# A change to a kernel

A Trainium2 kernel in raw Bass for eight cores. Each change is traced through the code before it is run; then its result is given, and at the end why.

## The reference

~~~python
import math
import jax, jax.numpy as jnp
from jax import lax
import numpy as np
D_MODEL = 1024
BATCH = 4
SEQ = 8192
DEPTH = 1
HEAD_DIM = 64
ATTN_HEADS = 8
KV_HEADS = 2
Q_PER_KV = ATTN_HEADS // KV_HEADS
WINDOW = 128
BLOCK = 128
ATTN_WIDTH = ATTN_HEADS * HEAD_DIM
KV_WIDTH = KV_HEADS * HEAD_DIM
POOL_WINDOWS = (2, 4, 8, 16)
POOL_GROUPS = len(POOL_WINDOWS)
POOL_WIDTH = D_MODEL - ATTN_WIDTH
POOL_GROUP_DIM = POOL_WIDTH // POOL_GROUPS
MIX_WIDTH = ATTN_WIDTH + POOL_WIDTH
IN_WIDTH = ATTN_WIDTH + 2 * KV_WIDTH + POOL_WIDTH
D_FF = ((8 * D_MODEL // 3 + 127) // 128) * 128
N_MOD = 9
ALPHA = (2.0 * DEPTH) ** 0.25
BETA = (8.0 * DEPTH) ** -0.25
LN_EPS = 1e-5
NEG_INF = -1e30
kernel_name = "hybrid_swa_sink_pool_macaron_deepnorm_adaln"
def _ln_stats(x):
    xf = x.astype(jnp.float32)
    mu = jnp.mean(xf, axis=-1, keepdims=True)
    var = jnp.mean(jnp.square(xf - mu), axis=-1, keepdims=True)
    return (xf - mu) * lax.rsqrt(var + LN_EPS)
def layer_norm(x, g, b):
    y = _ln_stats(x) * g.astype(jnp.float32) + b.astype(jnp.float32)
    return y.astype(x.dtype)
def modulate(x, shift, scale):
    y = _ln_stats(x) * (1.0 + scale[:, None, :].astype(jnp.float32)) + shift[:, None, :].astype(jnp.float32)
    return y.astype(x.dtype)
def swiglu(h, w_gate, w_up, w_down):
    return (jax.nn.silu(h @ w_gate) * (h @ w_up)) @ w_down
def sliding_window_sink_attention(q, k, v, sinks):
    b, s = q.shape[0], q.shape[1]
    nb = s // BLOCK
    qb = q.reshape(b, nb, BLOCK, KV_HEADS, Q_PER_KV, HEAD_DIM)
    kb = k.reshape(b, nb, BLOCK, KV_HEADS, HEAD_DIM)
    vb = v.reshape(b, nb, BLOCK, KV_HEADS, HEAD_DIM)
    pad = ((0, 0), (1, 0), (0, 0), (0, 0), (0, 0))
    kcat = jnp.concatenate([jnp.pad(kb, pad)[:, :-1], kb], axis=2)
    vcat = jnp.concatenate([jnp.pad(vb, pad)[:, :-1], vb], axis=2)
    scores = jnp.einsum('bnqkgd,bnjkd->bnkgqj', qb, kcat).astype(jnp.float32) * (HEAD_DIM ** -0.5)
    qpos = jnp.arange(BLOCK)[:, None] + BLOCK
    kpos = jnp.arange(2 * BLOCK)[None, :]
    rel = qpos - kpos
    band = (rel >= 0) & (rel < WINDOW)
    blk = jnp.arange(nb)[:, None, None]
    valid = band[None] & ((blk > 0) | (kpos >= BLOCK)[None])
    scores = jnp.where(valid[None, :, None, None], scores, NEG_INF)
    sink = sinks.astype(jnp.float32).reshape(1, 1, KV_HEADS, Q_PER_KV, 1, 1)
    m = jnp.maximum(jnp.max(scores, axis=-1, keepdims=True), sink)
    p = jnp.exp(scores - m)
    probs = p / (jnp.sum(p, axis=-1, keepdims=True) + jnp.exp(sink - m))
    out = jnp.einsum('bnkgqj,bnjkd->bnqkgd', probs.astype(v.dtype), vcat)
    return out.reshape(b, s, ATTN_WIDTH)
def multiscale_pool(p, w_mix, ch_scale):
    b, s, _ = p.shape
    pf = p.astype(jnp.float32)
    cs = jnp.pad(jnp.cumsum(pf, axis=1), ((0, 0), (1, 0), (0, 0)))
    t = jnp.arange(s)
    pooled = []
    for g, w in enumerate(POOL_WINDOWS):
        sl = slice(g * POOL_GROUP_DIM, (g + 1) * POOL_GROUP_DIM)
        csg = cs[:, :, sl]
        lo = jnp.take(csg, jnp.maximum(t + 1 - w, 0), axis=1)
        cnt = jnp.minimum(t + 1, w).astype(jnp.float32)[None, :, None]
        pooled.append((csg[:, 1:] - lo) / cnt - pf[:, :, sl])
    pooled = jnp.stack(pooled, axis=2).astype(p.dtype)
    mixed = jnp.einsum('bsgc,gcd->bsgd', pooled, w_mix)
    return mixed.reshape(b, s, POOL_WIDTH) * ch_scale
def token_mix(h, w_in, sinks, pool_w_mix, pool_scale, w_out):
    b, s, _ = h.shape
    proj = h @ w_in
    q = proj[..., :ATTN_WIDTH].reshape(b, s, ATTN_HEADS, HEAD_DIM)
    k = proj[..., ATTN_WIDTH:ATTN_WIDTH + KV_WIDTH].reshape(b, s, KV_HEADS, HEAD_DIM)
    v = proj[..., ATTN_WIDTH + KV_WIDTH:ATTN_WIDTH + 2 * KV_WIDTH].reshape(b, s, KV_HEADS, HEAD_DIM)
    pin = proj[..., ATTN_WIDTH + 2 * KV_WIDTH:]
    a = sliding_window_sink_attention(q, k, v, sinks)
    m = multiscale_pool(pin, pool_w_mix, pool_scale)
    return jnp.concatenate([a, m], axis=-1) @ w_out
def setup_inputs(seed: int = 0) -> dict:
    key = jax.random.key(seed)
    ks = jax.random.split(key, 24)
    L, D, F = DEPTH, D_MODEL, D_FF
    nrm = lambda k, shape, s: jax.random.normal(k, shape, jnp.float32) * s
    col_scale = jnp.concatenate([
        jnp.ones((ATTN_WIDTH + KV_WIDTH,), jnp.float32),
        jnp.full((KV_WIDTH + POOL_WIDTH,), BETA, jnp.float32)])
    return {
        "x": nrm(ks[0], (BATCH, SEQ, D), 1.0),
        "c": nrm(ks[1], (BATCH, D), 1.0),
        "w_ada": nrm(ks[2], (L, D, N_MOD * D), 0.5 * D ** -0.5),
        "b_ada": nrm(ks[3], (L, N_MOD * D), 0.02),
        "ffn1_w_gate": nrm(ks[4], (L, D, F), D ** -0.5),
        "ffn1_w_up": nrm(ks[5], (L, D, F), BETA * D ** -0.5),
        "ffn1_w_down": nrm(ks[6], (L, F, D), BETA * F ** -0.5),
        "ln1_g": 1.0 + nrm(ks[7], (L, D), 0.02),
        "ln1_b": nrm(ks[8], (L, D), 0.02),
        "w_in": nrm(ks[9], (L, D, IN_WIDTH), D ** -0.5) * col_scale,
        "attn_sinks": nrm(ks[10], (L, ATTN_HEADS), 0.5),
        "pool_w_mix": nrm(ks[11], (L, POOL_GROUPS, POOL_GROUP_DIM, POOL_GROUP_DIM), POOL_GROUP_DIM ** -0.5),
        "pool_scale": 1.0 + nrm(ks[12], (L, POOL_WIDTH), 0.1),
        "w_out": nrm(ks[13], (L, MIX_WIDTH, D), BETA * MIX_WIDTH ** -0.5),
        "ln2_g": 1.0 + nrm(ks[14], (L, D), 0.02),
        "ln2_b": nrm(ks[15], (L, D), 0.02),
        "ffn2_w_gate": nrm(ks[16], (L, D, F), D ** -0.5),
        "ffn2_w_up": nrm(ks[17], (L, D, F), BETA * D ** -0.5),
        "ffn2_w_down": nrm(ks[18], (L, F, D), BETA * F ** -0.5),
        "ln3_g": 1.0 + nrm(ks[19], (L, D), 0.02),
        "ln3_b": nrm(ks[20], (L, D), 0.02),
    }
def reference(x, c, w_ada, b_ada, ffn1_w_gate, ffn1_w_up, ffn1_w_down, ln1_g, ln1_b,
              w_in, attn_sinks, pool_w_mix, pool_scale, w_out, ln2_g, ln2_b,
              ffn2_w_gate, ffn2_w_up, ffn2_w_down, ln3_g, ln3_b):
    b = x.shape[0]
    for l in range(DEPTH):
        mod = (jax.nn.silu(c) @ w_ada[l] + b_ada[l]).reshape(b, N_MOD, D_MODEL)
        sh1, sc1, g1 = mod[:, 0], mod[:, 1], mod[:, 2]
        sh2, sc2, g2 = mod[:, 3], mod[:, 4], mod[:, 5]
        sh3, sc3, g3 = mod[:, 6], mod[:, 7], mod[:, 8]
        h = modulate(x, sh1, sc1)
        y = swiglu(h, ffn1_w_gate[l], ffn1_w_up[l], ffn1_w_down[l])
        x = layer_norm(ALPHA * x + 0.5 * g1[:, None, :] * y, ln1_g[l], ln1_b[l])
        h = modulate(x, sh2, sc2)
        y = token_mix(h, w_in[l], attn_sinks[l], pool_w_mix[l], pool_scale[l], w_out[l])
        x = layer_norm(ALPHA * x + g2[:, None, :] * y, ln2_g[l], ln2_b[l])
        h = modulate(x, sh3, sc3)
        y = swiglu(h, ffn2_w_gate[l], ffn2_w_up[l], ffn2_w_down[l])
        x = layer_norm(ALPHA * x + 0.5 * g3[:, None, :] * y, ln3_g[l], ln3_b[l])
    return x
~~~

## The kernel

This version passes the check below. Parts that the changes do not touch are left out, as marked.

~~~python
import numpy as np
import ml_dtypes
from collections import deque
from contextlib import ExitStack
import concourse.bass as bass
import concourse.mybir as mybir
from concourse.bass_utils import run_bass_kernel_spmd
F32 = mybir.dt.float32
BF16 = mybir.dt.bfloat16
ALU = mybir.AluOpType
AF = mybir.ActivationFunctionType
D = 1024
FF = 2816
NFC = 22
SEQ = 8192
NOWN = 32
NBLK = 33
TOK_OWN = 4096
ALPHA = 2.0 ** 0.25
LN_EPS = 1e-5
EPS_POST = LN_EPS / (ALPHA * ALPHA)
POOL_WINDOWS = (2, 4, 8, 16)
ENG = ("pe", "act", "dve", "pool", "sp")
PG = 2048
NPAGE = 33
GSC = (0.5 / ALPHA, 1.0 / ALPHA, 0.5 / ALPHA)
class Buf:
    def __init__(self, name):
        self.name = name
        self.last_w = None
        self.readers = {}
        self.overlaps = []
def tie(a, b):
    a.overlaps.append(b)
    b.overlaps.append(a)
class Prog:
    def __init__(self, nc, es):
        self.nc = nc
        self.es = es
        self.sems = {e: es.enter_context(nc.semaphore("s_" + e)) for e in ENG}
        self.cnt = {e: 0 for e in ENG}
        self.dcnt = {}
        self.q = {e: [] for e in ENG}
        self.waited = {e: {} for e in ENG}
    def sem(self, name):
        self.sems[name] = self.es.enter_context(self.nc.semaphore(name))
        self.dcnt[name] = 0
        return name
    def op(self, eng, fn, reads=(), writes=(), dma=None, waits=()):
        need = {}
        def add(ev):
            if ev is not None and need.get(ev[0], 0) < ev[1]:
                need[ev[0]] = ev[1]
        for b in reads:
            add(b.last_w)
        for b in writes:
            for o in [b] + b.overlaps:
                add(o.last_w)
                for ev in o.readers.items():
                    add(ev)
        for ev in waits:
            add(ev)
        wl = []
        for k, v in need.items():
            if k == eng == "pe":
                continue
            if self.waited[eng].get(k, 0) >= v:
                continue
            self.waited[eng][k] = v
            wl.append((k, v))
        if dma is not None:
            self.dcnt[dma] += 16
            ev = (dma, self.dcnt[dma])
        else:
            self.cnt[eng] += 1
            ev = (eng, self.cnt[eng])
        self.q[eng].append((wl, fn, ev))
        for b in reads:
            if b.readers.get(ev[0], 0) < ev[1]:
                b.readers[ev[0]] = ev[1]
        for b in writes:
            b.last_w = ev
            b.readers = {}
        return ev
    def flush(self, block):
        qs, sems = self.q, self.sems
        def mk(eng):
            def body(e):
                for wl, fn, ev in qs[eng]:
                    for k, v in wl:
                        e.wait_ge(sems[k], v)
                    fn(e).then_inc(sems[ev[0]], 1 if ev[0] in ENG else 16)
            return body
        block.tensor(mk("pe"))
# ... lines 95 to 99 left out
    def __init__(self, P, name, tiles):
        self.t = tiles
        self.B = [Buf(f"{name}{i}") for i in range(len(tiles))]
        self.ld = [P.sem(f"l_{name}{i}") for i in range(len(tiles))]
        self.st = [P.sem(f"t_{name}{i}") for i in range(len(tiles))]
        self.free = deque(range(len(tiles)))
class Banks:
    def __init__(self):
        self.busy = [False] * 8
        self.stamp = [0] * 8
        self.clock = 0
        self.B = [Buf(f"ps{i}") for i in range(8)]
    def get(self, n):
        best = None
        for b in range(8):
            if self.busy[b] or (n == 2 and (b % 2 or self.busy[b + 1])):
                continue
            key = max(self.stamp[b:b + n])
            if n == 1 and not self.busy[b ^ 1]:
                key += 4
            if best is None or key < best[0]:
                best = (key, b)
        b = best[1]
        for i in range(b, b + n):
            self.busy[i] = True
        return b
    def free(self, b, n):
        self.clock += 1
        for i in range(b, b + n):
            self.busy[i] = False
            self.stamp[i] = self.clock
def build_program():
    nc = bass.Bass("TRN2", target_bir_lowering=False)
    def din(name, shape, dt=F32):
        return nc.dram_tensor(name, list(shape), dt, kind="ExternalInput").ap()
    x_c = din("x_c", [NBLK, 128, D])
    c_row = din("c_row", [1, D])
    adaT = din("adaT", [72, 128, D])
    bcol_d = din("bcol", [128, 72])
# ... lines 139 to 145 left out
    small_d = din("small", [128, 9])
    ident_d = din("ident", [128, 128], BF16)
    masks_d = din("masks", [128, 3 * 128], BF16)
    amat_d = din("amat", [128, 12 * 128], BF16)
    out_c = nc.dram_tensor("out_c", [NOWN, 128, D], F32, kind="ExternalOutput").ap()
    scr_x1 = nc.dram_tensor("scr_x1", [NBLK, 128, D], F32).ap()
    scr_x2 = nc.dram_tensor("scr_x2", [NOWN, 128, D], F32).ap()
    scr_n = [nc.dram_tensor(f"scr_n{i}", [NBLK, 128, D], BF16).ap() for i in range(3)]
    scr_g = [nc.dram_tensor(f"scr_g{i}", [1, D], F32).ap() for i in range(3)]
    with ExitStack() as es:
        P = Prog(nc, es)
        def sb(name, shape, dt=F32):
            return es.enter_context(nc.sbuf_tensor("t_" + name, list(shape), dt))
        W = sb("W", [128, NPAGE * PG], BF16)
        aTt = sb("aT", [128, NFC * 512], BF16)
        hT = sb("hT", [128, 8, 512], BF16)
# ... lines 162 to 167 left out
        crow = sb("crow", [128, D])
        ident = sb("ident", [128, 128], BF16)
        ones = sb("ones", [128, 64], BF16)
        msc = sb("msc", [128, 9, 8])
        bcol = sb("bcol", [128, 9, 8])
        small = sb("small", [128, 9])
# ... lines 174 to 181 left out
        ps = es.enter_context(nc.psum_tensor("ps", [128, 8, 512], F32))
        aT = aTt[:].rearrange("p (f n) -> p f n", n=512)
        n_t = [nn[:, i * D:(i + 1) * D] for i in range(3)]
        B_page = [Buf(f"pg{i}") for i in range(NPAGE)]
# ... lines 186 to 195 left out
        B_crow, s_crow = Buf("crow"), P.sem("d_crow")
        B_const, s_const = Buf("const"), P.sem("d_const")
        B_msc = [Buf(f"msc{r}") for r in range(9)]
# ... lines 199 to 204 left out
        bk = Banks()
        def bp(b, n=1):
            return bk.B[b:b + n]
        def pair(b):
            return ps[:, b:b + 2, :].rearrange("p a n -> p (a n)")
# ... lines 210 to 213 left out
        LNP = [(lng0, B_lng, s_lng, lnb0, B_lnb, s_lnb), (crow, B_crow, s_crow, gate, B_gate, s_gate),
               (lng0, B_lng, s_lng, lnb0, B_lnb, s_lnb)]
        AO = 5120
# ... lines 217 to 228 left out
        def region(name, lo, hi):
            b = Buf(name)
            for f in range(NFC):
                if f * 512 < hi and lo < (f + 1) * 512:
                    tie(b, B_aT[f])
            return b
        def inpage(name, *pages):
            b = Buf(name)
            for p in pages:
                tie(b, B_page[p])
            return b
# ... lines 240 to 261 left out
        H = [hT[:], aTt[:, 0:4096].rearrange("p (k n) -> p k n", n=512), n_t[2].rearrange("p (k n) -> p k n", n=128)]
        B_H = [[Buf(f"hT{i}") for i in range(8)], [region(f"hB{i}", i * 512, (i + 1) * 512) for i in range(8)], [nr.B[2]] * 8]
        s_H = [[P.sem(f"d_h{i}{q}") for q in range(2)] for i in range(3)]
        lanes = {"post": deque(), "pre": deque(), "w": deque()}
        def tick(n=1):
            for _ in range(n):
                for q in lanes.values():
                    while q:
                        try:
                            next(q[0])
                            break
                        except StopIteration:
                            q.popleft()
        def finish_lane(*names):
            while any(lanes[k] for k in names):
                tick()
        def take(ring):
            while not ring.free:
                tick()
            return ring.free.popleft()
        def gtake(ring):
            while not ring.free:
                yield
            return ring.free.popleft()
        ctr = {"sg": 0, "pre": 0, "post": 0}
        def nxt(k, n):
            v = ctr[k] % n
            ctr[k] += 1
            return v
        def stat_slot(lane):
            return nxt(lane, 4) + (4 if lane == "pre" else 0)
        def load(dst, src, buf, sem, eng="sp", reads=(), waits=()):
            return P.op(eng, lambda e: e.dma_start(out=dst, in_=src), reads=reads, writes=[buf], dma=sem, waits=waits)
        def load_ln(i, both=(0, 1)):
            g, Bg, sg_, b, Bb, sb_ = LNP[i]
            if 0 in both:
                load(g[:], lng_d[i].partition_broadcast(128), Bg, sg_)
            if 1 in both:
                load(b[:], lnb_d[i].partition_broadcast(128), Bb, sb_)
        def gu_page(f, fc):
            return fc if f == 0 else (11 + fc if fc < 8 else 14 + fc if fc < 19 else fc)
        def dn_page(f, fc):
            return 22 + fc // 2 if f == 0 else fc // 2
        def dn_off(f, fc):
            return (22 * PG if f == 0 else 0) + fc * D
        def cast_gu(f, fc, waits=()):
            p = gu_page(f, fc)
            P.op("pool", lambda e: e.dma_start(out=W[:, p * PG:(p + 1) * PG], in_=wgu_d[f][fc]), writes=[B_page[p]],
                 dma=s_page[p], waits=waits)
        def cast_dn(f, i):
            p = dn_page(f, 2 * i)
            P.op("pool", lambda e: e.dma_start(out=W[:, p * PG:(p + 1) * PG].rearrange("p (c n) -> p c n", n=D),
                                               in_=wdn_d[f][2 * i:2 * i + 2].rearrange("c p n -> p c n")),
                 writes=[B_page[p]], dma=s_page[p])
        def xs_load(src, B_src, waits=()):
            k = yield from gtake(xs)
            load(xs_t[k][:], src, xs.B[k], xs.ld[k], reads=[B_src], waits=waits)
            return k
        def dot(v, Bs, j):
            r, kk = divmod(j, 8)
            P.op("dve", lambda e: e.scalar_tensor_tensor(out=v, in0=v, scalar=1.0, in1=crow[:], op0=ALU.mult,
                                                         op1=ALU.mult, accum_out=msc[:, r, kk:kk + 1]),
                 reads=Bs + [B_crow], writes=Bs + [B_msc[r]])
            if kk == 7:
                mod_bias(r)
        def gate_out(i):
            r = 3 * i + 2
            P.op("dve", lambda e: e.tensor_scalar_mul(out=gsq[:, 0:8], in0=msc[:, r, :], scalar1=GSC[i]),
                 reads=[B_msc[r]], writes=[B_gsq])
            P.op("dve", lambda e: e.transpose(out=gsT[:], in_=gsq[:]), reads=[B_gsq], writes=[B_gsT])
            to = scr_g[i].rearrange("o (k q j) -> (o k) q j", q=4, j=32)
            for q in range(4):
                ev = P.op("sp", lambda e, q=q: e.dma_start(out=to[:, q, :], in_=gsT[32 * q:32 * q + 8, :]), reads=[B_gsT], dma=s_scg)
            B_scg[i].last_w = ev
        def mod_bias(r):
            if r % 3 == 2:
                P.op("dve", lambda e: e.tensor_tensor(out=msc[:, r, :], in0=msc[:, r, :], in1=bcol[:, r, :], op=ALU.add),
                     reads=[B_const, B_msc[r]], writes=[B_msc[r]])
                gate_out(r // 3)
            else:
                P.op("dve", lambda e: e.scalar_tensor_tensor(out=msc[:, r, :], in0=msc[:, r, :], scalar=float(r % 3),
                                                             in1=bcol[:, r, :], op0=ALU.add, op1=ALU.add),
                     reads=[B_const, B_msc[r]], writes=[B_msc[r]])
        def staged(items, use, ahead=2, rest=0, waits=()):
            pend = deque()
            for i, (src, B_src) in enumerate(items):
                k = yield from xs_load(src, B_src, waits if i == 0 else ())
                pend.append((k, i))
                yield
# ... lines 351 to 360 left out
        def mods(lo, hi, ahead, rest=0):
            def use(k, i):
                dot(xs_t[k][:], [xs.B[k]], lo + i)
                xs.free.append(k)
            yield from staged([(adaT[j], B_none) for j in range(lo, hi)], use, ahead, rest)
        def load_gate(i, dst, buf, sem):
            load(dst, scr_g[i].partition_broadcast(128), buf, sem, reads=[B_scg[i]])
        def fold_out():
# ... lines 369 to 379 left out
            def use(k, c):
# ... lines 381 to 383 left out
                else:
                    b = bk.get(2)
                    def mm(e):
                        for h in range(2):
                            ins = e.matmul(ps[:, b + h, :], lhsT=xs_t[kw][:, c * 128:(c + 1) * 128],
                                           rhs=xs_t[k][:, h * 512:(h + 1) * 512], start=True, stop=True)
                        return ins
# ... lines 391 to 399 left out
            yield from staged([(w_out_d[(c + 4) % 8], B_none) for c in range(8)], use, 1)
        def stats(src, B_src, s):
            for h in range(2):
                P.op("dve", lambda e, h=h: e.bn_stats(out=stt[:, s, h, :], in_=src[:, h * 512:(h + 1) * 512]), reads=[B_src], writes=[B_st[s]])
        def finish_stats(s, eps):
            P.op("dve", lambda e: e.bn_aggr(out=mv[:, s, :], in_=stt[:, s, :, :].rearrange("p a s -> p (a s)")), reads=[B_st[s]], writes=[B_st[s]])
            P.op("dve", lambda e: e.tensor_scalar_add(out=rs[:, s, 0:1], in0=mv[:, s, 1:2], scalar1=eps), reads=[B_st[s]], writes=[B_st[s]])
            P.op("pool", lambda e: e.tensor_tensor(out=rs[:, s, 1:2], in0=rs[:, s, 0:1], in1=mhalf[:], op=ALU.pow),
                 reads=[B_st[s], B_ones], writes=[B_rs[s]])
        def normalize(dst, B_dst, src, B_src, s):
            P.op("dve", lambda e: e.tensor_scalar(out=dst, in0=src, scalar1=mv[:, s, 0:1], scalar2=rs[:, s, 1:2], op0=ALU.subtract, op1=ALU.mult),
                 reads=[B_src, B_st[s], B_rs[s]], writes=[B_dst])
        def store(dst, B_dst, ring, k, eng="pool"):
            P.op(eng, lambda e: e.dma_start(out=dst, in_=ring.t[k] if ring is nr else ring.t[k][:]), reads=[ring.B[k]], writes=[B_dst],
                 dma=(ring.st if eng == "pool" else s_na)[k])
        def load_hT(a, blks, hb, rows=None):
            nb = len(blks)
            src = scr_n[a][blks[0]:blks[0] + nb].rearrange("b p d -> (b p) d")
            for q in range(2):
                P.op("sp", lambda e, q=q: e.dma_start_transpose(out=H[hb][:, 4 * q:4 * q + 4, 0:nb * 128], in_=src[:, q * 512:(q + 1) * 512]),
                     reads=[B_n[a][b] for b in blks], writes=B_H[hb][4 * q:4 * q + 4], dma=s_H[hb][q])
        def modulate(mi, hb, nb, engs):
            for kc in range(8):
                sc, sh = msc[:, 3 * mi + 1, kc:kc + 1], msc[:, 3 * mi, kc:kc + 1]
                v = H[hb][:, kc, 0:nb * 128]
                rd = [B_H[hb][kc], B_msc[3 * mi], B_msc[3 * mi + 1]]
                if engs[kc] == "d":
                    P.op("dve", lambda e, v=v, sc=sc, sh=sh: e.tensor_scalar(out=v, in0=v, scalar1=sc, scalar2=sh, op0=ALU.mult, op1=ALU.add),
                         reads=rd, writes=[B_H[hb][kc]])
                else:
                    P.op("act", lambda e, v=v, sc=sc, sh=sh: e.activation(out=v, in_=v, func=AF.Identity, scale=sc, bias=sh),
                         reads=rd, writes=[B_H[hb][kc]])
        def pre_gen(f, blks, done, waits=()):
            a = 2 * f
            pend, stq = deque(), deque()
            def use(k, i):
                s = stat_slot("pre")
                stats(xs_t[k], xs.B[k], s)
                finish_stats(s, LN_EPS)
                pend.append((k, s, blks[i]))
            def norm():
                k, s, blk = pend.popleft()
                kn = yield from gtake(nr)
                normalize(n_t[kn], nr.B[kn], xs_t[k][:], xs.B[k], s)
                xs.free.append(k)
                yield
                yield
                store(scr_n[a][blk], B_n[a][blk], nr, kn, "act")
                nr.free.append(kn)
                done.append(blk)
            src = [(x_c[b], B_none) if f == 0 else (scr_x2[b], B_x2[b]) for b in blks]
            for _ in staged(src, use, 1, waits=waits):
                yield
                if pend:
                    yield from norm()
            while pend:
                yield from norm()
        outs = []
        def post_gen(f, k, blk):
# ... lines 459 to 477 left out
            stats(r, B, s2)
            yield
            finish_stats(s2, LN_EPS)
            kn = yield from gtake(nr)
            yield
            normalize(n_t[kn], nr.B[kn], r[:], B, s2)
            store(scr_n[1][blk], B_n[1][blk], nr, kn)
            xs.free.append(k)
            nr.free.append(kn)
        def gateup(f, fc, T, split=False):
            b = bk.get(2)
            pg = gu_page(f, fc)
            def mm(e, kcs=range(8)):
                for kc in kcs:
                    for gu in range(2):
                        o = pg * PG + gu * 1024 + kc * 128
                        ins = e.matmul(ps[:, b + gu, 0:T], lhsT=W[:, o:o + 128], rhs=hT[:, kc, 0:T], start=(kc == 0), stop=(kc == 7))
                return ins
            def mg(e):
                for gu in range(2):
                    for kc in range(8):
                        o = pg * PG + gu * 1024 + kc * 128
                        ins = e.matmul(ps[:, b + gu, 0:T], lhsT=W[:, o:o + 128], rhs=hT[:, kc, 0:T], start=(kc == 0), stop=(kc == 7))
                return ins
            if split:
                for kc in range(8):
                    P.op("pe", lambda e, kc=kc: mm(e, [kc]), reads=[B_page[pg], B_H[0][kc]], writes=bp(b, 2))
            else:
                P.op("pe", mg, reads=[B_page[pg]] + B_H[0], writes=bp(b, 2))
            i = nxt("sg", 2)
            P.op("act", lambda e: e.activation(out=sgt[:, i, 0:T], in_=ps[:, b, 0:T], func=AF.Silu), reads=bp(b), writes=[B_sg[i]])
            P.op("dve", lambda e: e.tensor_tensor(out=aT[:, fc, 0:T], in0=ps[:, b + 1, 0:T], in1=sgt[:, i, 0:T], op=ALU.mult),
                 reads=bp(b + 1) + [B_sg[i]], writes=[B_aT[fc]])
            bk.free(b, 2)
        def down_mm(f, b, h, bank, lo, hi):
            def mm(e):
                for fc in range(lo, hi):
                    o = dn_off(f, fc) + h * 512
                    ins = e.matmul(ps[:, bank, :], lhsT=aT[:, fc, b * 128:(b + 1) * 128], rhs=W[:, o:o + 512],
                                   start=(fc == 0), stop=(fc == NFC - 1))
                return ins
            P.op("pe", mm, reads=B_aT[lo:hi] + [B_page[p] for p in sorted({dn_page(f, fc) for fc in range(lo, hi)})], writes=bp(bank))
        def fetch(f, b):
            src, B_src = (x_c, [B_none] * NBLK) if f == 0 else (scr_x2, B_x2)
            k = take(xs)
            load(xs_t[k][:], src[b], xs.B[k], xs.ld[k], reads=[B_src[b]])
            return k
        def gated(bank, h):
            P.op("dve", lambda e: e.tensor_tensor(out=ps[:, bank, :], in0=ps[:, bank, :], in1=gate[:, h * 512:(h + 1) * 512], op=ALU.mult),
                 reads=bp(bank) + [B_gate], writes=bp(bank))
        def residual(f, k, bank, blk):
            P.op("dve", lambda e: e.tensor_tensor(out=xs_t[k][:], in0=pair(bank), in1=xs_t[k][:], op=ALU.add),
                 reads=bp(bank, 2) + [xs.B[k]], writes=[xs.B[k]])
            bk.free(bank, 2)
            lanes["post"].append(post_gen(f, k, blk))
        def ffn(f, tiles, g_hook, d_hook, fc0=0):
            for t, blks in enumerate(tiles):
                nb = len(blks)
                last = t + 1 == len(tiles)
                first = f == 0 and t == 0
                ready = []
                for fc in range(fc0 if t == 0 else 0, NFC):
                    gateup(f, fc, nb * 128, first and fc == 0)
                    if fc == (10 if first else max(5, fc0)) and not last:
                        lanes["pre"].append(pre_gen(f, tiles[t + 1], ready, [(s_page[13], 16)] if first else ()))
                    g_hook(t, fc)
                    tick(2)
                if first:
                    finish_lane("pre")
                    load_hT(0, tiles[1], 0)
                    modulate(0, 0, 4, "aaaaaaaa")
                    bs = [bk.get(2) for _ in range(4)]
                    for i in range(NFC // 2):
                        for b in range(4):
                            for h in range(2):
                                down_mm(0, b, h, bs[b] + h, 2 * i, 2 * i + 2)
                    ys = []
                    for b in range(4):
                        k = take(xs)
                        P.op("act", lambda e, k=k, b=b: e.activation(out=xs_t[k][:], in_=pair(bs[b]), func=AF.Copy), reads=bp(bs[b], 2),
                             writes=[xs.B[k]])
                        bk.free(bs[b], 2)
                        ys.append(k)
                    lanes["w"].append(first_gate(ys, blks))
                    continue
                if not last:
                    while len(ready) < len(tiles[t + 1]):
                        tick()
                xk = [fetch(f, blks[0])]
                for b in range(nb):
                    bank = bk.get(2)
                    if b == 0:
                        down_mm(f, b, 0, bank, 0, 20)
                        down_mm(f, b, 0, bank, 20, NFC)
                    else:
                        down_mm(f, b, 0, bank, 0, NFC)
                    if b + 1 < nb:
                        xk.append(fetch(f, blks[b + 1]))
                    if b == 0 and not last:
                        load_hT(2 * f, tiles[t + 1], 0)
                        modulate(2 * f, 0, len(tiles[t + 1]), "aaaaaaaa")
                    gated(bank, 0)
                    tick()
                    if last:
                        d_hook(b, 0)
                    down_mm(f, b, 1, bank + 1, 0, NFC)
                    gated(bank + 1, 1)
                    if last and f == 0 and b == nb - 1:
                        load_ln(1, (1,))
                    residual(f, xk[b], bank, blks[b])
                    if last:
                        d_hook(b, 1)
                    tick(2)
        def proj_qk(hb, blks, c):
            T = len(blks) * 128
            b = bk.get(1)
            def mm(e):
                for kc in range(8):
                    ins = e.matmul(ps[:, b, 0:T], lhsT=win_v[:, kc, c * 128:(c + 1) * 128], rhs=H[hb][:, kc, 0:T], start=(kc == 0), stop=(kc == 7))
                return ins
# ... lines 598 to 606 left out
        def proj_v(hb, j, b):
            p0 = bk.get(2)
            def mm(e):
                for kc in range(8):
                    l = H[hb][:, kc, j * 128:(j + 1) * 128]
                    for h in range(2):
                        ins = e.matmul(ps[:, p0 + h, 0:320], lhsT=l, rhs=win_v[:, kc, 640 + h * 320:960 + h * 320], start=(kc == 0), stop=(kc == 7))
                return ins
# ... lines 615 to 620 left out
        def e_slot(n):
            return n % 2 + (2 if n < 2 else 0)
        def scores(n):
            gb, iE = n + 1, e_slot(n)
            qb = (n // 4) % 2
            for jj in range(2):
                sl = (gb - 2 + jj) % 8
                b = bk.get(2)
                def mm(e, sl=sl, b=b):
                    for kv in range(2):
                        ins = e.matmul(ps[:, b + kv, :].rearrange("p (c q) -> p c q", c=4), lhsT=kT[kv * 64:(kv + 1) * 64, sl, :],
                                       rhs=qT[qb][kv * 64:(kv + 1) * 64, :, (n % 4) * 128:(n % 4 + 1) * 128], start=True, stop=True)
                    return ins
                P.op("pe", mm, reads=[B_kT[sl], B_qT[qb]], writes=bp(b, 2))
                P.op("act", lambda e, jj=jj, b=b: e.activation(out=E_v[iE][:, jj, :, :], in_=ps[:, b:b + 2, :], func=AF.Exp, scale=0.125),
                     reads=bp(b, 2), writes=[B_Ej[iE][jj]])
                bk.free(b, 2)
                mi = 0 if jj else (2 if n == 0 else 1)
                ev = E_v[iE][:, jj, :, :].rearrange("p k (c q) -> p (k c) q", q=128)
                P.op("dve", lambda e, ev=ev, mi=mi: e.tensor_tensor(out=ev, in0=ev, in1=masks[:, mi, :].unsqueeze(1).to_broadcast([128, 8, 128]),
                                                                    op=ALU.mult), reads=[B_Ej[iE][jj], B_am], writes=[B_Ej[iE][jj]])
        def attend(n, between=None):
            gb, iE, iA = n + 1, e_slot(n), n % 2
            sp_, sc_ = (gb - 1) % 6, gb % 6
            b = bk.get(2)
            def mm(e):
                for jj in range(2):
                    for kv in range(2):
                        ins = e.matmul(ps[kv * 64:(kv + 1) * 64, b + 1, :], lhsT=ones[:], rhs=E_v[iE][:, jj, kv, :],
                                       start=(jj == 0), stop=(jj == 1))
                return ins
            def mo(e):
                for jj, sl in ((0, sp_), (1, sc_)):
                    for kv in range(2):
                        ins = e.matmul(ps[kv * 64:(kv + 1) * 64, b, :], lhsT=vp[:, sl, kv * 64:(kv + 1) * 64], rhs=E_v[iE][:, jj, kv, :],
                                       start=(jj == 0), stop=(jj == 1))
                return ins
# ... lines 658 to 661 left out
            def mmp(e):
                for g in range(4):
                    e.matmul(ps[:, b2, g * 128:(g + 1) * 128], lhsT=vp[:, sp_, 128 + g * 128:256 + g * 128], rhs=amat[:, g, :], start=True, stop=False)
                    ins = e.matmul(ps[:, b2, g * 128:(g + 1) * 128], lhsT=vp[:, sc_, 128 + g * 128:256 + g * 128], rhs=amat[:, a0 + g, :],
                                   start=False, stop=True)
                return ins
# ... lines 668 to 681 left out
        def mix_stats(k):
            s = stat_slot("post")
            stats(xs_t[k], xs.B[k], s)
            finish_stats(s, EPS_POST)
            return s
        def mix_norm(k, s, n):
            r, B = xs_t[k], xs.B[k]
            lg, Bg, _, lb, Bb, _ = LNP[1]
            P.op("dve", lambda e: e.scalar_tensor_tensor(out=r[:], in0=r[:], scalar=mv[:, s, 0:1], in1=lg[:], op0=ALU.subtract, op1=ALU.mult),
                 reads=[B, B_st[s], Bg], writes=[B])
            P.op("act", lambda e: e.activation(out=r[:], in_=r[:], func=AF.Copy, scale=rs[:, s, 1:2]), reads=[B, B_rs[s]], writes=[B])
            P.op("pool", lambda e: e.tensor_tensor(out=r[:], in0=r[:], in1=lb[:], op=ALU.add), reads=[B, Bb], writes=[B])
            store(scr_x2[n], B_x2[n], xs, k)
            xs.free.append(k)
        def mix_out(n, k):
            iA = n % 2
            b = bk.get(2)
            def mm(e):
                for h in range(2):
                    for c in range(8):
                        l = attn_v[iA][:, c, :] if c < 4 else pool_v[iA][:, c - 4, :]
                        ins = e.matmul(ps[:, b + h, :], lhsT=l, rhs=wo_v[:, c, h * 512:(h + 1) * 512], start=(c == 0), stop=(c == 7))
                return ins
            P.op("pe", mm, reads=[B_attn[iA], B_pool[iA]] + B_page[5:9], writes=bp(b, 2))
            P.op("dve", lambda e: e.tensor_tensor(out=xs_t[k][:], in0=pair(b), in1=xs_t[k][:], op=ALU.add),
                 reads=bp(b, 2) + [xs.B[k]], writes=[xs.B[k]])
            bk.free(b, 2)
        tiles0 = [[4 * t + i for i in range(4)] for t in range(6)] + [[24 + 3 * t + i for i in range(3)] for t in range(3)]
        tiles1 = [[4 * t + i for i in range(4)] for t in range(8)]
        load(crow[:], c_row.partition_broadcast(128), B_crow, s_crow)
        for i in range(4):
            load(x0_v[i], x_c[i], B_x0[i], s_x0[i])
        for dst, src in ((bcol[:].rearrange("p r k -> p (r k)"), bcol_d), (ident[:], ident_d), (small[:], small_d)):
            ev = P.op("act", lambda e, dst=dst, src=src: e.dma_start(out=dst, in_=src), dma=s_const)
        B_const.last_w = ev
        P.op("act", lambda e: e.activation(out=crow[:], in_=crow[:], func=AF.Silu), reads=[B_crow], writes=[B_crow])
        P.op("dve", lambda e: e.memset(ones[:], 1.0), writes=[B_ones])
        P.op("dve", lambda e: e.memset(mhalf[:], -0.5), writes=[B_ones])
        P.op("dve", lambda e: e.memset(gsq[:], 0.0), writes=[B_gsq])
        stage = [W[:, (17 + j) * PG:(18 + j) * PG].bitcast(F32) for j in range(16)]
        s_ada = [P.sem(f"d_ada{j}") for j in range(16)]
        ada_ev = []
        for j in range(16):
            ada_ev.append(load(stage[j], adaT[j], B_page[17 + j], s_ada[j]))
        kns0 = [(n_t[take(nr)], nr.B[i]) for i in range(3)] + [(n0_v, B_n0)]
        for i, (dst, B_dst) in enumerate(kns0):
            P.op("act", lambda e, i=i, dst=dst: e.activation(out=dst, in_=x0_v[i], func=AF.Identity, accum_out=ss[:, i, 0:1]),
                 reads=[B_x0[i]], writes=[B_dst, B_ss[i]])
            P.op("act", lambda e, i=i: e.activation(out=ss[:, i, 0:1], in_=ss[:, i, 0:1], func=AF.Copy, scale=-1.0 / D),
                 reads=[B_ss[i]], writes=[B_ss[i]])
            P.op("act", lambda e, i=i, dst=dst: e.activation(out=dst, in_=x0_v[i], func=AF.Square, bias=ss[:, i, 0:1], accum_out=ss[:, i, 1:2]),
                 reads=[B_x0[i], B_ss[i]], writes=[B_dst, B_ss[i]])
            P.op("pool", lambda e, i=i: e.tensor_scalar(out=ss[:, i, 1:2], in0=ss[:, i, 1:2], scalar1=1.0 / D, scalar2=LN_EPS, op0=ALU.mult,
                                                        op1=ALU.add), reads=[B_ss[i]], writes=[B_ss[i]])
            P.op("pool", lambda e, i=i: e.tensor_tensor(out=ss[:, i, 2:3], in0=ss[:, i, 1:2], in1=mhalf[:], op=ALU.pow),
                 reads=[B_ss[i], B_ones], writes=[B_ss[i]])
        for i, (dst, B_dst) in enumerate(kns0):
            P.op("act", lambda e, i=i: e.activation(out=ss[:, i, 3:4], in_=ss[:, i, 0:1], func=AF.Copy, scale=ss[:, i, 2:3]),
                 reads=[B_ss[i]], writes=[B_ss[i]])
            P.op("act", lambda e, i=i, dst=dst: e.activation(out=dst, in_=x0_v[i], func=AF.Identity, scale=ss[:, i, 2:3], bias=ss[:, i, 3:4]),
                 reads=[B_x0[i], B_ss[i]], writes=[B_dst])
        P.op("act", lambda e: e.activation(out=small[:, 0:4], in_=small[:, 0:4], func=AF.Exp), reads=[B_const], writes=[B_const])
        for j in range(16):
            dot(stage[j], [B_page[17 + j]], j)
        for fc in range(NFC):
            cast_gu(0, fc, waits=[ada_ev[12]] if fc == 0 else ())
        for i in range(NFC // 2):
            cast_dn(0, i)
        for q in range(2):
            b0 = bk.get(2)
            tv = ps[:, b0:b0 + 2, :].bitcast(BF16).rearrange("p a (b n) -> p (a b) n", n=512)
            def tr(e, q=q, tv=tv):
                for j in range(4):
                    kc = 4 * q + j
                    for b in range(4):
                        ins = e.transpose(out=tv[:, j, b * 128:(b + 1) * 128], in_=kns0[b][0][:, kc * 128:(kc + 1) * 128], identity=ident[:])
                return ins
            P.op("pe", tr, reads=[B for _, B in kns0] + [B_const], writes=bp(b0, 2))
            for j in range(4):
                kc = 4 * q + j
                sc, sh = msc[:, 1, kc:kc + 1], msc[:, 0, kc:kc + 1]
                rd = bp(b0, 2) + [B_msc[0], B_msc[1]]
                if j // 2:
                    P.op("dve", lambda e, j=j, kc=kc, sc=sc, sh=sh, tv=tv: e.tensor_scalar(out=hT[:, kc, :], in0=tv[:, j, :], scalar1=sc, scalar2=sh,
                                                                                         op0=ALU.mult, op1=ALU.add), reads=rd, writes=[B_H[0][kc]])
                else:
                    P.op("act", lambda e, j=j, kc=kc, sc=sc, sh=sh, tv=tv: e.activation(out=hT[:, kc, :], in_=tv[:, j, :], func=AF.Identity,
                                                                                      scale=sc, bias=sh), reads=rd, writes=[B_H[0][kc]])
            bk.free(b0, 2)
        nr.free.extend((0, 1, 2))
        def first_gate(ys, blks):
            spots = [(lng0[:], [B_lng], s_lng), (lnb0[:], [B_lnb], s_lnb), (gate[:], [B_gate], s_gate),
                     (nn[:, 0:2 * D].bitcast(F32), [nr.B[0], nr.B[1]], s_nn)]
            nr.free.remove(0)
            nr.free.remove(1)
            def ld(j):
                v, Bs, sm = spots[j % 4]
                P.op("sp", lambda e: e.dma_start(out=v, in_=adaT[16 + j]), writes=Bs, dma=sm, waits=[(s_page[30], 16)])
            for j in range(4):
                ld(j)
            for j in range(8):
                dot(spots[j % 4][0], spots[j % 4][1], 16 + j)
                if j < 4:
                    ld(j + 4)
                yield
            nr.free.extend((0, 1))
            load_gate(0, gate[:], B_gate, s_gate)
            load_ln(0)
            yield
            for b in range(4):
                k = yield from xs_load(x_c[blks[b]], B_none)
                yield
                y = ys[b]
                P.op("dve", lambda e, y=y: e.tensor_tensor(out=xs_t[y][:], in0=xs_t[y][:], in1=gate[:], op=ALU.mult),
                     reads=[xs.B[y], B_gate], writes=[xs.B[y]])
                yield
                P.op("dve", lambda e, y=y, k=k: e.tensor_tensor(out=xs_t[y][:], in0=xs_t[y][:], in1=xs_t[k][:], op=ALU.add),
                     reads=[xs.B[y], xs.B[k]], writes=[xs.B[y]])
                xs.free.append(k)
                lanes["post"].append(post_gen(0, y, blks[b]))
                yield
        own0 = [1, 2, 3, 4]
        def g_hook0(t, fc):
            if t == 1 and fc == 12:
                lanes["w"].append(mods(24, 72, 1, 3))
            if t == len(tiles0) - 1:
# ... lines 808 to 820 left out
                if fc == NFC - 1:
# ... lines 822 to 824 left out
                    modulate(1, 0, 4, "aaaaaaaa")
        def d_hook0(b, h):
            if (b, h) == (0, 0):
                proj_qk(2, [0], 4)
# ... lines 829 to 834 left out
            elif (b, h) == (1, 0):
                proj_qk(0, own0, 2)
                proj_qk(0, own0, 3)
            elif (b, h) == (1, 1):
                proj_v(0, 0, 1)
                proj_v(0, 1, 2)
                scores(0)
            elif (b, h) == (2, 0):
                scores(1)
        ffn(0, tiles0, g_hook0, d_hook0)
        xk = {}
        def fetch_x1(n):
            k = take(xs)
            load(xs_t[k][:], scr_x1[n + 1], xs.B[k], xs.ld[k], reads=[B_x1[n + 1]])
            xk[n] = k
        nxt_tile = [[4 * t + 1 + j for j in range(4)] for t in range(9)]
        load_hT(1, nxt_tile[1], 1)
        attend(0)
        proj_v(0, 2, 3)
# ... lines 854 to 860 left out
        G = 0
        def more_g():
            nonlocal G
            gateup(1, G, 512)
            G += 1
        def proj(hb, nb, what):
            for kind, j in what:
                if kind == "v":
                    proj_v(hb, j, nb[j])
                else:
                    proj_qk(hb, nb, j)
# ... lines 872 to 935 left out
        for fc in (19, 20, 21):
# ... lines 937 to 941 left out
        finish_lane("post")
        P.op("pool", lambda e: e.nop(), waits=outs)
        with nc.Block() as blk:
            P.flush(blk)
    return nc
_NC_CACHE = {}
# ... lines 948 to 953 left out
    first = np.zeros((4, 128, 128), np.float32)
# ... lines 955 to 967 left out
def kernel(x, c, w_ada, b_ada, ffn1_w_gate, ffn1_w_up, ffn1_w_down, ln1_g, ln1_b,
# ... lines 969 to 976 left out
    cur, prev, gen, first = _consts()
    def gu(wg, wu):
        a = np.stack([f32(wg[0]), f32(wu[0])]).reshape(2, 8, 128, NFC, 128)
        return np.ascontiguousarray(a.transpose(3, 2, 0, 1, 4)).reshape(NFC, 128, PG)
# ... lines 981 to 988 left out
    small = np.zeros((128, 9), np.float32)
# ... lines 990 to 1025 left out
~~~

## The check

Each version is built for the chip and then run in the instruction-level simulator with its race detector on. The run must end, and the outputs must be finite and agree with the reference within bounds. A version can fail by a data race, a semaphore race, a deadlock, NaN or inf, wrong values, a read of memory that it has not written, or a refusal by the build. The simulator fills memory that was never written with NaN and refuses most reads of bytes that still belong to an earlier tile.

## Change 1, to the kernel above

~~~diff
--- before.py
+++ after.py
@@ -484,26 +484,18 @@
             store(scr_n[1][blk], B_n[1][blk], nr, kn)
             xs.free.append(k)
             nr.free.append(kn)
-        def gateup(f, fc, T, split=False):
+        def gateup(f, fc, T):
             b = bk.get(2)
             pg = gu_page(f, fc)
-            def mm(e, kcs=range(8)):
-                for kc in kcs:
-                    for gu in range(2):
-                        o = pg * PG + gu * 1024 + kc * 128
-                        ins = e.matmul(ps[:, b + gu, 0:T], lhsT=W[:, o:o + 128], rhs=hT[:, kc, 0:T], start=(kc == 0), stop=(kc == 7))
-                return ins
             def mg(e):
                 for gu in range(2):
                     for kc in range(8):
                         o = pg * PG + gu * 1024 + kc * 128
                         ins = e.matmul(ps[:, b + gu, 0:T], lhsT=W[:, o:o + 128], rhs=hT[:, kc, 0:T], start=(kc == 0), stop=(kc == 7))
                 return ins
-            if split:
-                for kc in range(8):
-                    P.op("pe", lambda e, kc=kc: mm(e, [kc]), reads=[B_page[pg], B_H[0][kc]], writes=bp(b, 2))
-            else:
-                P.op("pe", mg, reads=[B_page[pg]] + B_H[0], writes=bp(b, 2))
+            P.op("pe", mg, reads=[B_page[pg]] + B_H[0], writes=bp(b, 2))
+            swiglu(fc, b, T)
+        def swiglu(fc, b, T):
             i = nxt("sg", 2)
             P.op("act", lambda e: e.activation(out=sgt[:, i, 0:T], in_=ps[:, b, 0:T], func=AF.Silu), reads=bp(b), writes=[B_sg[i]])
             P.op("dve", lambda e: e.tensor_tensor(out=aT[:, fc, 0:T], in0=ps[:, b + 1, 0:T], in1=sgt[:, i, 0:T], op=ALU.mult),
@@ -537,7 +529,7 @@
                 first = f == 0 and t == 0
                 ready = []
                 for fc in range(fc0 if t == 0 else 0, NFC):
-                    gateup(f, fc, nb * 128, first and fc == 0)
+                    gateup(f, fc, nb * 128)
                     if fc == (10 if first else max(5, fc0)) and not last:
                         lanes["pre"].append(pre_gen(f, tiles[t + 1], ready, [(s_page[13], 16)] if first else ()))
                     g_hook(t, fc)
@@ -708,12 +700,13 @@
             bk.free(b, 2)
         tiles0 = [[4 * t + i for i in range(4)] for t in range(6)] + [[24 + 3 * t + i for i in range(3)] for t in range(3)]
         tiles1 = [[4 * t + i for i in range(4)] for t in range(8)]
+        for dst, src in ((small[:], small_d), (bcol[:].rearrange("p r k -> p (r k)"), bcol_d), (ident[:], ident_d)):
+            ev = P.op("act", lambda e, dst=dst, src=src: e.dma_start(out=dst, in_=src), dma=s_const)
+        B_const.last_w = ev
         load(crow[:], c_row.partition_broadcast(128), B_crow, s_crow)
         for i in range(4):
             load(x0_v[i], x_c[i], B_x0[i], s_x0[i])
-        for dst, src in ((bcol[:].rearrange("p r k -> p (r k)"), bcol_d), (ident[:], ident_d), (small[:], small_d)):
-            ev = P.op("act", lambda e, dst=dst, src=src: e.dma_start(out=dst, in_=src), dma=s_const)
-        B_const.last_w = ev
+        P.op("act", lambda e: e.activation(out=small[:, 0:4], in_=small[:, 0:4], func=AF.Exp), reads=[B_const], writes=[B_const])
         P.op("act", lambda e: e.activation(out=crow[:], in_=crow[:], func=AF.Silu), reads=[B_crow], writes=[B_crow])
         P.op("dve", lambda e: e.memset(ones[:], 1.0), writes=[B_ones])
         P.op("dve", lambda e: e.memset(mhalf[:], -0.5), writes=[B_ones])
@@ -722,7 +715,7 @@
         s_ada = [P.sem(f"d_ada{j}") for j in range(16)]
         ada_ev = []
         for j in range(16):
-            ada_ev.append(load(stage[j], adaT[j], B_page[17 + j], s_ada[j]))
+            ada_ev.append(load(stage[j], adaT[8 * (j % 2) + j // 2], B_page[17 + j], s_ada[j]))
         kns0 = [(n_t[take(nr)], nr.B[i]) for i in range(3)] + [(n0_v, B_n0)]
         for i, (dst, B_dst) in enumerate(kns0):
             P.op("act", lambda e, i=i, dst=dst: e.activation(out=dst, in_=x0_v[i], func=AF.Identity, accum_out=ss[:, i, 0:1]),
@@ -740,34 +733,49 @@
                  reads=[B_ss[i]], writes=[B_ss[i]])
             P.op("act", lambda e, i=i, dst=dst: e.activation(out=dst, in_=x0_v[i], func=AF.Identity, scale=ss[:, i, 2:3], bias=ss[:, i, 3:4]),
                  reads=[B_x0[i], B_ss[i]], writes=[B_dst])
-        P.op("act", lambda e: e.activation(out=small[:, 0:4], in_=small[:, 0:4], func=AF.Exp), reads=[B_const], writes=[B_const])
-        for j in range(16):
-            dot(stage[j], [B_page[17 + j]], j)
-        for fc in range(NFC):
-            cast_gu(0, fc, waits=[ada_ev[12]] if fc == 0 else ())
+        for fc in range(17):
+            cast_gu(0, fc, waits=[ada_ev[{0: 8, 2: 13}[fc]]] if fc in (0, 2) else ())
+        tb = [bk.get(2) for _ in range(2)]
+        tv = [ps[:, b0:b0 + 2, :].bitcast(BF16).rearrange("p a (b n) -> p (a b) n", n=512) for b0 in tb]
+        for q in range(2):
+            def tr(e, q=q):
+                for j in range(4):
+                    kc = 4 * q + j
+                    for b in range(4):
+                        ins = e.transpose(out=tv[q][:, j, b * 128:(b + 1) * 128], in_=kns0[b][0][:, kc * 128:(kc + 1) * 128], identity=ident[:])
+                return ins
+            P.op("pe", tr, reads=[B for _, B in kns0] + [B_const], writes=bp(tb[q], 2))
+        gb = [bk.get(2) for _ in range(2)]
+        for kc in range(8):
+            Bm = Buf(f"m{kc}")
+            for r in range(2):
+                v = stage[2 * kc + r]
+                P.op("dve", lambda e, v=v, r=r, kc=kc: e.scalar_tensor_tensor(out=v, in0=v, scalar=1.0, in1=crow[:], op0=ALU.mult, op1=ALU.mult,
+                                                                             accum_out=msc[:, r, kc:kc + 1]),
+                     reads=[B_page[17 + 2 * kc + r], B_crow], writes=[B_page[17 + 2 * kc + r], Bm])
+            for r in range(2):
+                ev = P.op("dve", lambda e, r=r, kc=kc: e.scalar_tensor_tensor(out=msc[:, r, kc:kc + 1], in0=msc[:, r, kc:kc + 1], scalar=float(r),
+                                                                             in1=bcol[:, r, kc:kc + 1], op0=ALU.add, op1=ALU.add),
+                          reads=[B_const, Bm], writes=[Bm])
+                B_msc[r].last_w = ev
+            P.op("act", lambda e, kc=kc: e.activation(out=hT[:, kc, :], in_=tv[kc // 4][:, kc % 4, :], func=AF.Identity,
+                                                      scale=msc[:, 1, kc:kc + 1], bias=msc[:, 0, kc:kc + 1]),
+                 reads=bp(tb[kc // 4], 2) + [Bm], writes=[B_H[0][kc]])
+            def mm(e, kc=kc):
+                for fc in range(2):
+                    for gu in range(2):
+                        o = gu_page(0, fc) * PG + gu * 1024 + kc * 128
+                        ins = e.matmul(ps[:, gb[fc] + gu, :], lhsT=W[:, o:o + 128], rhs=hT[:, kc, :], start=(kc == 0), stop=(kc == 7))
+                return ins
+            P.op("pe", mm, reads=[B_page[0], B_page[1], B_H[0][kc]], writes=bp(gb[0], 2) + bp(gb[1], 2))
+        for fc in range(17, NFC):
+            cast_gu(0, fc)
         for i in range(NFC // 2):
             cast_dn(0, i)
         for q in range(2):
-            b0 = bk.get(2)
-            tv = ps[:, b0:b0 + 2, :].bitcast(BF16).rearrange("p a (b n) -> p (a b) n", n=512)
-            def tr(e, q=q, tv=tv):
-                for j in range(4):
-                    kc = 4 * q + j
-                    for b in range(4):
-                        ins = e.transpose(out=tv[:, j, b * 128:(b + 1) * 128], in_=kns0[b][0][:, kc * 128:(kc + 1) * 128], identity=ident[:])
-                return ins
-            P.op("pe", tr, reads=[B for _, B in kns0] + [B_const], writes=bp(b0, 2))
-            for j in range(4):
-                kc = 4 * q + j
-                sc, sh = msc[:, 1, kc:kc + 1], msc[:, 0, kc:kc + 1]
-                rd = bp(b0, 2) + [B_msc[0], B_msc[1]]
-                if j // 2:
-                    P.op("dve", lambda e, j=j, kc=kc, sc=sc, sh=sh, tv=tv: e.tensor_scalar(out=hT[:, kc, :], in0=tv[:, j, :], scalar1=sc, scalar2=sh,
-                                                                                         op0=ALU.mult, op1=ALU.add), reads=rd, writes=[B_H[0][kc]])
-                else:
-                    P.op("act", lambda e, j=j, kc=kc, sc=sc, sh=sh, tv=tv: e.activation(out=hT[:, kc, :], in_=tv[:, j, :], func=AF.Identity,
-                                                                                      scale=sc, bias=sh), reads=rd, writes=[B_H[0][kc]])
-            bk.free(b0, 2)
+            bk.free(tb[q], 2)
+        for fc in range(2):
+            swiglu(fc, gb[fc], 512)
         nr.free.extend((0, 1, 2))
         def first_gate(ys, blks):
             spots = [(lng0[:], [B_lng], s_lng), (lnb0[:], [B_lnb], s_lnb), (gate[:], [B_gate], s_gate),
@@ -841,7 +849,7 @@
                 scores(0)
             elif (b, h) == (2, 0):
                 scores(1)
-        ffn(0, tiles0, g_hook0, d_hook0)
+        ffn(0, tiles0, g_hook0, d_hook0, 2)
         xk = {}
         def fetch_x1(n):
             k = take(xs)
~~~

### Trace

1. The hunks in order.
 - `gateup` loses `split` and the local `mm`; its tail becomes `swiglu(fc, b, T)`, touching sgt, aT and two banks.
 - `ffn` calls `gateup` with three arguments.
 - The const DMAs (`s_const`) move ahead of the crow load, with order small, bcol, ident. The Exp on `small` moves ahead of the Silu on crow.
 - Stage loads take `adaT[8 * (j % 2) + j // 2]`.
 - Casts 0 to 16 come first, with waits on `ada_ev[8]` and `ada_ev[13]`. Then come the transposes into two bank pairs, a loop over kc (dots, bias, hT write, matmuls for fc 0 and 1), casts 17 to 21, the dn casts, the frees and two `swiglu` calls.
 - `ffn(0, ...)` gets fc0 = 2.

2. Does the split-out `swiglu` keep its bindings? `b`, `i`, `T` and `fc` are its own parameters or locals, so each lambda holds its own values at flush. `gateup` frees its pair through `bk.free(b, 2)` inside `swiglu`. The printed caller `gateup(1, G, 512)` passes three arguments and fits. The only printed caller with a fourth argument is the one changed in `ffn`.

3. Are the constants ready where they are used? Three DMAs on `s_const` total 48, and `B_const.last_w` is set to ("d_const", 48). The Exp waits for 48, the only value at which all three have landed; the Trainium skill's DMA page says intermediate values prove nothing, and none is used. The Exp writes `B_const`, so last_w becomes its ACT event. DVE reads of `bcol` and the PE read of `ident` wait on that event, which follows the 48. Order is carried through ACT. Silu waits on `B_crow` separately.

4. Does the stage permutation match the dots? j = 0 loads adaT[0], j = 1 adaT[8], j = 2 adaT[1], j = 9 adaT[12], j = 15 adaT[15]. The loop uses `v = stage[2 * kc + r]`. At kc = 0 r = 1 that is stage[1] = adaT[8], which is row 1, column 0. At kc = 4 r = 1 it is stage[9] = adaT[12], row 1, column 4. At kc = 7 r = 1 it is stage[15] = adaT[15]. The original split `divmod(j, 8)` gives the same targets. Each dot declares `B_page[17 + 2 * kc + r]`, the Buf that the load wrote, so it waits for that slot's own semaphore at 16.

5. Do casts overrun stage bytes? The first seventeen casts use pages 0 to 16, while the stage occupies 17 to 32. The rest, `for fc in range(17, NFC)` and pages 22 to 32 of `cast_dn`, are recorded after all dots. The dots list those pages in `writes`, so each cast waits on the DVE event. The lookup `{0: 8, 2: 13}[fc]` is evaluated only when fc is 0 or 2, so no KeyError arises. Semaphores `d_ada8` and `d_ada13` get one increment each.

6. Is the new Buf `Bm` enough for the msc columns? For one kc the DVE order is dot r=0, dot r=1, bias r=0, bias r=1. Each writes Bm, so each waits on the previous; `op` drops same-engine waits only for `k == eng == "pe"`. The warning that a DRAIN does not protect a read after write on VectorE is thus met by a semaphore. Bias r=0 reads column 0, written by the first dot, and waits on the later second dot. The scalar `float(r)` gives 0 for shift and 1 for scale, as `mod_bias` did with `r % 3`. ACT reads Bm, whose last_w is the bias of r = 1, so both columns are final. In0, in1 and out are all [128,1] fp32 in SBUF, which VectorE accepts.

7. Do later readers of `B_msc[0]` and `B_msc[1]` see the writes? `B_msc[r].last_w = ev` is set by hand each trip; after kc = 7 it is the last bias for that r, and earlier DVE events have smaller counts. `modulate(0, ...)` waits on both. Later `dot` calls start at index 16, row 2, so rows 0 and 1 are not rewritten by the printed code.

8. Banks: the first two `bk.get(2)` give 0 and 2, the next two 4 and 6, all free at the start. `tv[0]` views banks 0 and 1, `tv[1]` banks 2 and 3, each as four rows of 512 bf16, the shape used before. PE transposes write 0 to 3; ACT reads them after the PE event of their pair. Meanwhile PE matmuls write 4 to 7. Can a PE write meet an ACT read in one bank? During the loop PE touches only 4 to 7 and ACT only 0 to 3, so there is no collision. Later reuse of 0 to 3 waits on the ACT readers recorded in `bk.B`.

9. Accumulation: kc = 0 has start in each of four banks, kc = 1 to 6 add, kc = 7 stops. There is one group per bank, so the clearing of has_written over a whole bank, described in the Trainium skill's PSUM page, cannot hit a neighbour group. Is hT[:, kc] ready? The matmul reads `B_H[0][kc]`, last written by ACT in the same trip, and pages 0 and 1, whose cast semaphores it waits on.

10. Late binding: `tr` and `mm` read `kns0`, `tv`, `gb` and `stage` when flushed. q and kc are defaults, and fc, gu, j and b inside are local loops. No printed line rebinds `gb` or `tv` at this level; `scores` and `attend` have a local gb. Lines 872 to 935 are left out.

11. Can the queues lock? SP loads wait on nothing printed from later engines. Pool finishes its small ss operations, which need ACT statistics, then casts 0 to 16, which need stage loads. DVE needs stage and crow. ACT needs Bm and the transposes. PE needs pages 0 and 1. Casts 17 onwards wait for DVE dots, which need none of those pages' casts. No edge returns.

12. `swiglu` for fc 0 and 1 reads banks 4 to 7, with last_w the kc = 7 PE event, and writes aT[0] and aT[1]. If x0 or n0 lies there (definitions left out), `region` ties make it wait on ACT and PE readers. The mult takes one PSUM input and one SBUF input, so it stays within VectorE's limit of one PSUM tensor.

13. `ffn` starts at fc = 2 for t = 0. All 22 aT chunks are filled: 0 and 1 by the new code, 2 to 21 by the loop. The prefetch stays at fc = 10 for the first tile and at max(5, 2) = 5 otherwise, as before. The skipped g_hook trips are t = 0; its printed conditions are t == 1 and the last tile.

14. Weighing: no fault follows from the printed lines. The riskiest new access is the per-column ACT read of `msc` before the whole row is done; `reads=bp(tb[kc // 4], 2) + [Bm]` closes it. What remains is hidden rebinding of closed-over names. A pass is expected.

Verdict before the run: it passes the check (chance of passing: 90 in 100).

### Result

The version passed the check. It also gave the right result on a Trainium2 chip.

## Why change 1 passed

A near version produced NaN or inf:

~~~text
NonfiniteError: t_W has 41 nan elements, 0.250244140625%
~~~

From that version to this one:

~~~diff
--- before.py
+++ after.py
@@ -734,8 +734,6 @@
             P.op("act", lambda e, i=i, dst=dst: e.activation(out=dst, in_=x0_v[i], func=AF.Identity, scale=ss[:, i, 2:3], bias=ss[:, i, 3:4]),
                  reads=[B_x0[i], B_ss[i]], writes=[B_dst])
-        for fc in range(NFC):
+        for fc in range(17):
             cast_gu(0, fc, waits=[ada_ev[{0: 8, 2: 13}[fc]]] if fc in (0, 2) else ())
-        for i in range(NFC // 2):
-            cast_dn(0, i)
         tb = [bk.get(2) for _ in range(2)]
         tv = [ps[:, b0:b0 + 2, :].bitcast(BF16).rearrange("p a (b n) -> p (a b) n", n=512) for b0 in tb]
@@ -771,4 +769,8 @@
                 return ins
             P.op("pe", mm, reads=[B_page[0], B_page[1], B_H[0][kc]], writes=bp(gb[0], 2) + bp(gb[1], 2))
+        for fc in range(17, NFC):
+            cast_gu(0, fc)
+        for i in range(NFC // 2):
+            cast_dn(0, i)
         for q in range(2):
             bk.free(tb[q], 2)
~~~

The easiest place to break was the order in which casts and dots are recorded. `stage` lies over pages 17 to 32, and each dot lists `B_page[17 + 2 * kc + r]` in its writes. `op` builds waits only from accesses already recorded, so a cast waits for a dot only if it is recorded after it. In the passing version the early loop is `for fc in range(17)`, pages 0 to 16. `for fc in range(17, NFC)` and `cast_dn` come after the kc loop and so wait for the DVE dots. The rule comes from the code of `op`.

The near version recorded all casts first. Those to pages 17 to 32 waited only for the stage loads. The dots then waited for the casts, took bf16 weights as fp32 rows, and stored fp32 products over the weights. Every access is ordered, so no race appears, but the data are wrong.

The message fits: 41 elements at 0.250244140625% means 16384, one 128 by 128 weight slice. Low halves of fp32 words read as bf16 have an all-ones exponent about once in 256, or about 0.2% of all elements. The reader is likely a `gateup` matmul on such a page; the message names only `t_W`.

The trace in hindsight. The forecast was right. Step 5 decided it: it places casts 17 onwards and `cast_dn` after the dots and names the DVE wait, exactly what the near version lacked. Step 14 ranked the per-column read of `msc` as riskier, though the near failure lay in step 5's place. Step 6 has one false phrase, "reads column 0": the bias of r = 0 reads row 0, column kc, `msc[:, r, kc:kc + 1]`; its conclusion stands. Step 10 wrongly lists `stage` among the names that `tr` and `mm` read when flushed: neither reads it, and `v = stage[2 * kc + r]` is evaluated when the dot is recorded and bound as a default; its conclusion stands too. The stage permutation, banks 0 to 7 and the start at fc = 2 recount correctly. Steps 10, 12 and 13 leaned on left-out lines (rebinding, the place of x0 and n0, `g_hook0`); the pass settles those doubts for the simulator, and the chip run gave the right result.

To carry over. When loads are moved earlier over memory that is borrowed as staging, check that each load to a borrowed page is still recorded after the last use of the staged data, because a tracker like `op` orders accesses only as they are recorded.
